# A change to a kernel

A Trainium2 kernel in Tile. Each change is traced through the code before it is run; then its result is given, and at the end why.

## The inputs

From the reference program:

~~~python
D_MODEL = 1024
BATCH = 1
SEQ = 1024
DEPTH = 1
MLA_HEADS = 8
QK_NOPE = 64
QK_ROPE = 32
V_HEAD = 64
Q_LORA = 256
KV_LORA = 128
ROPE_THETA = 10000.0
Q_BLOCK = 128
MLA_WIDTH = MLA_HEADS * V_HEAD
RWKV_HEADS = 8
RWKV_HEAD = 64
RWKV_WIDTH = RWKV_HEADS * RWKV_HEAD
DECAY_LORA = 64
A_LORA = 64
GATE_LORA = 128
GN_EPS = 64e-5
N_BRANCHES = 2
MIX_WIDTH = MLA_WIDTH + RWKV_WIDTH
FFN_HIDDEN = 2816
CONV_WIDTH = 3
NORM_EPS = 1e-6
MLA_COLS = Q_LORA + KV_LORA + QK_ROPE
RWKV_COLS = 3 * RWKV_WIDTH + A_LORA + 2 * DECAY_LORA + 2 * GATE_LORA
GATE_COLS = N_BRANCHES * D_MODEL
IN_COLS = MLA_COLS + RWKV_COLS + GATE_COLS
kernel_name = "hybrid_mla_rwkv7_gated_encoder"
~~~

The reference program's inputs, by name, type and shape:

~~~text
x: float32 [1, 1024, 1024]
positions: int32 [1, 1024]
norm_mix_g: float32 [1, 1024]
w_in: float32 [1, 1024, 4448]
b_gate: float32 [1, 2, 1024]
q_a_norm_g: float32 [1, 256]
kv_a_norm_g: float32 [1, 128]
w_uq: float32 [1, 256, 768]
w_ukv: float32 [1, 128, 1024]
qn_norm_g: float32 [1, 64]
qr_norm_g: float32 [1, 32]
kn_norm_g: float32 [1, 64]
kr_norm_g: float32 [1, 32]
shift_mu: float32 [1, 2, 1984]
w0: float32 [1, 2, 512]
w2: float32 [1, 2, 64, 512]
a0: float32 [1, 512]
a2: float32 [1, 64, 512]
g2: float32 [1, 2, 128, 512]
k_k: float32 [1, 512]
k_a: float32 [1, 512]
r_k: float32 [1, 8, 64]
ln_x_g: float32 [1, 512]
ln_x_b: float32 [1, 512]
w_o: float32 [1, 1024, 1024]
w_merge: float32 [1, 1024, 1024]
norm_ffn_g: float32 [1, 1024]
w_ffn_gate: float32 [1, 1024, 2816]
w_ffn_up: float32 [1, 1024, 2816]
ffn_conv_w: float32 [1, 3, 2816]
ffn_conv_b: float32 [1, 2816]
w_ffn_down: float32 [1, 2816, 1024]
~~~

## The kernel

This version passes the check below. Parts that the changes do not touch are left out, as marked.

~~~python
import math
from contextlib import ExitStack
import numpy as np
import concourse.bass as bass
import concourse.tile as tile
from concourse import mybir
from concourse._compat import with_exitstack
F32 = mybir.dt.float32
R = mybir.dt.float32r
I32 = mybir.dt.int32
AF = mybir.ActivationFunctionType
ALU = mybir.AluOpType
AX_X = mybir.AxisListType.X
PSUM = bass.MemoryType.PSUM
DRAM = bass.MemoryType.DRAM
D = 1024
T = 1024
FFN = 2816
NF = FFN // 128
NCH = 16
C = 64
NPAIR = 4
DECAY = math.exp(-0.5)
GN_EPS = 64e-5
EPS = 1e-6
GROUPS = ((0, 6), (6, 12), (12, 17), (17, 22))
C_ID, C_B64, C_ONE, C_CTR, C_B16, C_MF, C_TI = 0, 128, 256, 384, 512, 640, 768
C_FREQ = 1280
C_EPS = 1281
C_GNE = 1282
C_KKB = 1283
NCONST = 1284
KK_SHIFT = 22
SC_BUFS = 2
NG_A = 8
XORDER = (("w", 0), ("x", 0), ("x", 1), ("w", 1), ("x", 2), ("x", 3), ("m", 0, 0), ("m", 0, 1), ("m", 1, 0), ("m", 1, 1),
          ("m", 0, 2), ("m", 1, 2), ("m", 0, 3), ("m", 1, 3), ("x", 4), ("x", 5), ("x", 6), ("x", 7), ("w", 2),
          *(("m", t, k) for k in range(4, 8) for t in range(2)), *(("m", 2, k) for k in range(8)))
PE_BUFS = 2
PH_BUFS = 5
PL_BUFS = 4
LAG = 4
PROLOGUE = {
    0: ((0, 0, "a0", 9), (0, 0, "a1", 9)), 6: ((0, 0, None, 2),), 7: ((0, 0, None, 2),), 8: ((0, 0, "inv", 9), (0, 1, "b0", 9)),
    10: ((0, 1, "b1", 9),), **{k: ((0, 1, None, 1),) for k in range(14, 20)}, 20: ((0, 1, "sb", 9),), 26: ((0, 0, "u", 9),),
    **{k: ((0, 1, None, 1),) for k in range(28, 32)}, 33: ((1, 0, "a0", 9),),
    38: ((0, 0, "y", 9),), 41: ((0, 0, "t", 9), (1, 0, "a1", 9),),
    **{k: ((1, 0, None, 1),) for k in range(48, 52)}, 52: ((1, 0, "inv", 9),), 60: ((1, 1, "b0", 9),),
}
SLOT = {
    0: ((1, 1, "b1", 9),), **{k: ((1, 1, None, 1),) for k in range(3, 9)}, 9: ((1, 1, "sb", 9),),
    **{k: ((1, 1, None, 1),) for k in range(11, 15)},
    13: ((1, 1, None, 1), (2, 0, "a0", 9), (1, 0, "u", 9)),
    14: ((1, 1, None, 1), (2, 0, "a1", 9),), 15: ((1, 0, "y", 9),), 17: ((1, 0, "t", 9),),
    18: ((2, 0, None, 2),), 19: ((2, 0, None, 2),), 22: ((2, 0, "inv", 9), (2, 1, "b0", 9),),
}
GN_AT = 8
QUOTA = (0.09, 0.205, 0.32, 0.435, 0.55, 0.665, 0.78, 1.0)
CT_BUFS = 2
VSPEC = (
    ("gmix", 8), ("bgate", 16), ("mp", 16), ("mn", 16), ("gqa", 2), ("gkva", 1), ("gqn", 1), ("gkn", 1),
    ("gq1", 1), ("gq2", 1), ("gkr", 1), ("w0f", 4), ("w0b", 4), ("a0", 4), ("kk", 4), ("ka", 4), ("rk", 4),
    ("lng", 4), ("lnb", 4), ("gffn", 8), ("cw0", NF), ("cw1", NF), ("cw2", NF), ("cb", NF),
)
VOFF = {}
_o = 0
for _n, _w in VSPEC:
    VOFF[_n] = _o
    _o += _w
NVEC = _o
T_CQ, T_CKV, T_L1, T_L2, T_GF, T_GB, T_RKV, T_GATE = 0, 2, 3, 4, 5, 6, 7, 19
NT_IN = 35
@with_exitstack
def block_kernel(ctx: ExitStack, tc: tile.TileContext, a):
    nc = tc.nc
    V, S, G = nc.vector, nc.scalar, nc.gpsimd
    mult, add, sub = ALU.mult, ALU.add, ALU.subtract
    H = (slice(0, 64), slice(64, 128))
    NOSYNC = mybir.DependencyInfo(mybir.DependencyClass.NoSync, mybir.DependencyReason.DATA)
    def pool(name, bufs=1, side="left", space=bass.MemoryType.SB):
        return tc.tile_pool(name=name, bufs=bufs, side=side, space=space, reuse_waits="tile")
    def psum(name, bufs=1, side="left"):
        return tc.tile_pool(name=name, bufs=bufs, side=side, space=PSUM, reuse_waits="tile")
    cp = ctx.enter_context(pool("cp"))
    dr = ctx.enter_context(tc.tile_pool(name="dr", bufs=1, space=DRAM))
    SETS = {AF.Exp: "natural_log_exp_and_others", AF.Ln: "natural_log_exp_and_others", AF.Sigmoid: "sigmoid_and_others",
            AF.Tanh: "sigmoid_and_others", AF.Sin: "trig_and_small", AF.Silu: "silu_and_others"}
    cur = {"set": None, "load": None, "group": []}
    def act(out, in_, func, **kw):
        name = SETS.get(func)
        if name is None:
            return S.activation(out, in_, func, **kw)
        if name != cur["set"]:
            ld = S.preload_act_table_set(name)
            for g in cur["group"]:
                tc.add_manual_dep(ld.ins, g.ins.name, NOSYNC, reason="table set order")
            if cur["load"] is not None and not cur["group"]:
                tc.add_manual_dep(ld.ins, cur["load"].ins.name, NOSYNC, reason="table set order")
            cur.update(set=name, load=ld, group=[])
        i = S.activation(out, in_, func, **kw)
        tc.add_manual_dep(i.ins, cur["load"].ins.name, NOSYNC, reason="table set order")
        cur["group"].append(i)
        return i
    cst = cp.tile([128, NCONST], F32, name="cst")
    nc.sync.dma_start(cst, a["consts"])
    vec = cp.tile([128, NVEC], F32, name="vec")
# ... lines 107 to 115 left out
    def vc(name, i=0, rows=slice(0, 128)):
        o = VOFF[name] + i
        return vec[rows, o:o + 1]
    def dt(name, shape):
        return dr.tile(shape, F32, name=name)
    d_gate = [dt(f"d_gate{j}", [128, T]) for j in range(16)]
    d_gl = [dt(f"d_gl{d}", [128, T]) for d in range(2)]
    d_rw = {q: [dt(f"d_{q}{p}", [128, T]) for p in range(NPAIR)]
            for q in ("r", "v", "kk", "x1", "x2", "s0", "s1", "bo")}
    d_qh = [dt(f"d_qh{h}", [96, T]) for h in range(8)]
# ... lines 126 to 131 left out
    d_vl = dt("d_vl", [4, 128, 8, 128])
    d_oa = [dt(f"d_oa{p}", [128, T]) for p in range(NPAIR)]
    d_ob = [dt(f"d_ob{p}", [128, T]) for p in range(NPAIR)]
    def halves(n=T):
        return [slice(i, i + 512) for i in range(0, n, 512)]
    def split(x, hi, lo, eng=None):
        S.copy(hi, x)
        (eng or G).tensor_tensor(out=lo, in0=x, in1=hi.bitcast(F32), op=sub)
    wpool = {}
    def wload(src, n, tag="w"):
        wp = wpool[tag]
        raw = wp.tile([128, n], F32, tag=f"{tag}raw", name=f"{tag}raw")
        nc.sync.dma_start(raw, src)
        hi = wp.tile([128, n], R, tag=f"{tag}hi", name=f"{tag}hi")
        lo = wp.tile([128, n], R, tag=f"{tag}lo", name=f"{tag}lo")
        split(raw, hi, lo)
        return hi, lo
    def mm3(ps, wh, wl, xs, first=True, last=True):
        n = len(xs)
        for k, (xh, xl) in enumerate(xs):
            ws = slice(k * 128, (k + 1) * 128)
            for hs in halves():
                nc.tensor.matmul(ps[:, hs], wh[:, ws], xh[:, hs], start=(first and k == 0), stop=False)
                nc.tensor.matmul(ps[:, hs], wh[:, ws], xl[:, hs], start=False, stop=False)
            for hs in halves():
                nc.tensor.matmul(ps[:, hs], wl[:, ws], xh[:, hs], start=False, stop=(last and k == n - 1))
    def mm32(ps, w, x, first=True, last=True):
        for hs in halves():
            nc.tensor.matmul(ps[:, hs], w, x[:, hs], start=first, stop=last)
    def rsqrt_(out, ss, scale, bias):
        act(out, ss, AF.Ln, scale=scale, bias=bias)
        act(out, out, AF.Exp, scale=-0.5)
    scb_ = ExitStack()
    cbp = scb_.enter_context(pool("cbp"))
    smask = cbp.tile([128, 512], F32, name="smask")
    G.memset(smask, 1.0)
    G.memset(smask.rearrange("p (c t) -> p c t", t=C)[:, :, 0:1], 0.0)
    TTt = [cbp.tile([128, NCH, C], F32, name=f"TT{d}") for d in range(2)]
# ... lines 170 to 176 left out
    rstd = hp.tile([128, T], F32, name="rstd")
    hx = [(hp.tile([128, T], R, name=f"hh{k}"), hp.tile([128, T], R, name=f"hl{k}")) for k in range(8)]
    wpool["w"] = saR.enter_context(pool("wpa", 2, side="right"))
    saL = ExitStack()
    psm = saL.enter_context(psum("psm", 2))
    ap_ = saL.enter_context(pool("ap"))
    cosT, sinT = (ap_.tile([128, T], F32, name=n) for n in ("cosT", "sinT"))
    cqh, cql = (ap_.tile([128, 2, T], R, name=n) for n in ("cqh", "cql"))
    ckh, ckl = (ap_.tile([128, T], R, name=n) for n in ("ckh", "ckl"))
    l1, l2 = (ap_.tile([128, T], F32, name=n) for n in ("l1", "l2"))
    a2w = ap_.tile([128, 512], F32, name="a2w")
    HT = (slice(0, 512), slice(512, 1024))
    def big():
        ps = psA.tile([128, T], F32, tag="b2", name="b2")
        return ps
    def up1():
        return psm.tile([128, 512], F32, tag="up", name="up")
    def ss1():
        return psm.tile([128, 512], F32, tag="ss", name="ss")
    def mmk(outs, wh, wl, x, first, last):
        xh, xl = x
        for o, hs in zip(outs, HT):
            nc.tensor.matmul(o, wh, xh[:, hs], start=first, stop=False)
            nc.tensor.matmul(o, wh, xl[:, hs], start=False, stop=False)
        for o, hs in zip(outs, HT):
            nc.tensor.matmul(o, wl, xh[:, hs], start=False, stop=last)
    cqps = [big(), big()]
    ckps = [up1(), up1()]
    first3 = [[cqps[0][:, hs] for hs in HT], [cqps[1][:, hs] for hs in HT], ckps]
    with pool("xp") as xp:
        xt = [xp.tile([128, T], F32, name=f"xt{k}") for k in range(8)]
        acc = xp.tile([128, T], F32, name="xacc")
        w3 = {}
        def wl3(t):
            w3[t] = wload(a["w_in"][t], 1024)
        def ld(k):
            nc.sync.dma_start(xt[k], a["xT"][k * 128:(k + 1) * 128, :])
            hh, hl = hx[k]
            S.activation(hh, xt[k], AF.Copy, scale=vc("gmix", k))
            V.scalar_tensor_tensor(out=hl, in0=xt[k], scalar=vc("gmix", k), in1=hh.bitcast(F32), op0=mult, op1=sub)
            if k == 0:
                S.activation(acc, xt[0], AF.Square)
            else:
                S.activation(xt[k], xt[k], AF.Square)
                G.tensor_tensor(out=acc, in0=acc, in1=xt[k], op=add)
        def mm(t, k):
            wh, wl = w3[t]
            ws = slice(k * 128, (k + 1) * 128)
            mmk(first3[t], wh[:, ws], wl[:, ws], hx[k], k == 0, k == 7)
        for step in XORDER:
            if step[0] == "w":
                wl3(step[1])
            elif step[0] == "x":
                ld(step[1])
            else:
                mm(step[1], step[2])
        for hs in HT:
            ss = ss1()
            nc.tensor.matmul(ss, ones, acc[:, hs], start=True, stop=True)
            rsqrt_(rstd[:, hs], ss, 1.0 / D, eps)
    tp = saL.enter_context(pool("tp", 3))
    wpool["s"] = saL.enter_context(pool("wps", 2))
    def tt(n, tag="tp", bufs=3, dtype=F32, w=T):
        return tp.tile([128, w], dtype, tag=tag, name=n, bufs=bufs)
    RV = ("rt", "kt", "vt", "at")
    def keep(i, n, dtype=F32):
        return tt(n, RV[i], 1, dtype)
# ... lines 244 to 250 left out
    c0 = ap_.tile([128, 16], F32, name="c0")
    om, on = VOFF["mp"], VOFF["mn"]
    V.tensor_tensor(out=c0, in0=vec[:, om:om + 16], in1=vec[:, on:on + 16], op=add)
    V.tensor_scalar(c0, c0, -1.0, 1.0, op0=mult, op1=add)
    ka1 = ap_.tile([128, 4], F32, name="ka1")
    oka = VOFF["ka"]
    V.tensor_scalar(ka1, vec[:, oka:oka + 4], -1.0, 1.0, op0=mult, op1=add)
    gqs = ap_.tile([128, 3], F32, name="gqs")
    for i, n in enumerate(("gqn", "gq1", "gq2")):
        V.tensor_scalar(gqs[:, i:i + 1], vc(n), 1.0 / math.sqrt(96.0), None, op0=mult)
    def inproj(j, done):
        wh, wl = wload(a["w_in"][j], 1024)
        ps = big()
        for k in range(8):
            ws = slice(k * 128, (k + 1) * 128)
            mmk([ps[:, hs] for hs in HT], wh[:, ws], wl[:, ws], hx[k], k == 0, k == 7)
            if k == 7:
                done(ps)
            yield 1280
    def shift(ps, i, out):
        u = tt("u", "u", 2)
        V.tensor_tensor(out=u, in0=ps, in1=rstd, op=mult)
        S.activation(out, u, AF.Identity, scale=c0[:, i:i + 1])
        V.scalar_tensor_tensor(out=out[:, 1:], in0=u[:, :-1], scalar=vc("mp", i), in1=out[:, 1:], op0=mult, op1=add)
        V.scalar_tensor_tensor(out=out[:, :-1], in0=u[:, 1:], scalar=vc("mn", i), in1=out[:, :-1], op0=mult, op1=add)
    def rotary_tables():
        posi = tp.tile([128, T], I32, tag="tp", name="posi", bufs=3)
        nc.sync.dma_start(posi, a["pos"].to_broadcast([128, T]))
        ang = tt("ang")
        V.tensor_copy(ang, posi)
        V.tensor_scalar(ang, ang, cst[:, C_FREQ:C_FREQ + 1], None, op0=mult)
        magic = 12582912.0
        for dst, off, fin in ((sinT, 0.0, 0.0), (cosT, 0.25, 0.5 * math.pi)):
            kq = tt("kq")
            V.tensor_scalar(kq, ang, 1.0 / (2 * math.pi), off, op0=mult, op1=add)
            V.tensor_scalar(kq, kq, magic, -magic, op0=add, op1=add)
            src = ang
            rest = 2 * math.pi
            for bits in (8, 8, 8, 24):
                if bits == 24:
                    cc = float(np.float32(rest))
                else:
                    m, e = math.frexp(rest)
                    cc = math.ldexp(math.floor(m * 2 ** bits), e - bits)
                rest -= cc
                V.scalar_tensor_tensor(out=dst, in0=kq, scalar=-cc, in1=src, op0=mult, op1=add)
                src = dst
            pi_ = 3.1415925
            if fin:
                V.tensor_scalar(dst, dst, fin, pi_, op0=add, op1=ALU.min)
                V.tensor_scalar(dst, dst, -pi_, None, op0=ALU.max)
            else:
                V.tensor_scalar(dst, dst, pi_, -pi_, op0=ALU.min, op1=ALU.max)
            act(dst, dst, AF.Sin)
    def norm_cq():
        sq = [tt("sq") for _ in range(2)]
        for i in range(2):
            S.activation(sq[i], cqs[i], AF.Square)
        G.tensor_tensor(out=sq[0], in0=sq[0], in1=sq[1], op=add)
        yield 3
        rs = tt("rs")
        for hs in HT:
            ss = ss1()
            nc.tensor.matmul(ss, ones, sq[0][:, hs], start=True, stop=True)
            rsqrt_(rs[:, hs], ss, 1.0 / 256, eps)
        for i in range(2):
            V.scalar_tensor_tensor(out=cqs[i], in0=cqs[i], scalar=vc("gqa", i), in1=rs, op0=mult, op1=mult)
            split(cqs[i], cqh[:, i, :], cql[:, i, :], V)
        yield 1
    def norm_ckv():
        sq = tt("sq")
        S.activation(sq, ckv, AF.Square)
        yield 3
        rs = tt("rs")
        for hs in HT:
            ss = ss1()
            nc.tensor.matmul(ss, ones, sq[:, hs], start=True, stop=True)
            rsqrt_(rs[:, hs], ss, 1.0 / 128, eps)
        V.scalar_tensor_tensor(out=ckv, in0=ckv, scalar=vc("gkva"), in1=rs, op0=mult, op1=mult)
        split(ckv, ckh, ckl, V)
        yield 1
    def key_rope():
        kro = slice(64, 128)
        sq = tt("sqk")
        S.activation(sq[kro, :], l2[kro, :], AF.Square)
        yield 3
        rs = tt("rsk")
        for hs in HT:
            ss = ss1()
            nc.tensor.matmul(ss[kro], cst[kro, C_ONE:C_ONE + 64], sq[kro, hs], start=True, stop=True)
            rsqrt_(rs[kro, hs], ss[kro], 1.0 / 32, eps[kro])
        kr = tt("kr")
        V.scalar_tensor_tensor(out=kr[kro, :], in0=l2[kro, :], scalar=vc("gkr", 0, kro), in1=rs[kro, :], op0=mult, op1=mult)
        yield 1
        A_, B_ = slice(64, 96), slice(96, 128)
        ka, kb = keep(0, "ka"), keep(1, "kb")
        V.tensor_tensor(out=ka[A_, :], in0=kr[A_, :], in1=cosT[A_, :], op=mult)
        V.tensor_tensor(out=kb[A_, :], in0=kr[B_, :], in1=sinT[B_, :], op=mult)
        V.tensor_tensor(out=ka[A_, :], in0=ka[A_, :], in1=kb[A_, :], op=sub)
        V.tensor_tensor(out=ka[B_, :], in0=kr[B_, :], in1=cosT[B_, :], op=mult)
        V.tensor_tensor(out=kb[B_, :], in0=kr[A_, :], in1=sinT[A_, :], op=mult)
        V.tensor_tensor(out=ka[B_, :], in0=ka[B_, :], in1=kb[B_, :], op=add)
        krh, krl = keep(2, "krh", R), keep(3, "krl", R)
        split(ka[kro, :], krh[kro, :], krl[kro, :], V)
        for dst, src in ((d_krh, krh), (d_krl, krl)):
            nc.sync.dma_start(dst[0:16, :], src[64:80, :].bitcast(F32))
            nc.sync.dma_start(dst[16:32, :], src[96:112, :].bitcast(F32))
        yield 0
    def up(ps, wh, wl, xs, hs):
        n = len(xs)
        for k, (xh, xl) in enumerate(xs):
            ws = slice(k * 128, (k + 1) * 128)
            nc.tensor.matmul(ps, wh[:, ws], xh[:, hs], start=(k == 0), stop=False)
            nc.tensor.matmul(ps, wh[:, ws], xl[:, hs], start=False, stop=False)
            nc.tensor.matmul(ps, wl[:, ws], xh[:, hs], start=False, stop=(k == n - 1))
    cqx = [(cqh[:, i, :], cql[:, i, :]) for i in range(2)]
    ckx = [(ckh, ckl)]
    def hnorm(sq, wts, n, ps, gains, outs):
        ss = ss1()
        nc.tensor.matmul(ss, wts, sq, start=True, stop=True)
        rs = tt("rsh", "hs", 4, w=512)
        rsqrt_(rs, ss, 1.0 / n, eps)
        for p_, g, o in zip(ps, gains, outs):
            V.scalar_tensor_tensor(out=o, in0=p_, scalar=g, in1=rs, op0=mult, op1=mult)
    def mla_nope(j, isq):
        xs, src, g, dh, dl = ((cqx, "w_uq", gqs[:, 0:1], d_qh, d_ql), (ckx, "w_uk", vc("gkn"), d_kh, d_kl))[0 if isq else 1]
        wh, wl = wload(a[src][j], 128 * len(xs), "s")
        i0 = 0 if isq else 1
        hi, lo = keep(i0, "hi", R), keep(2 + i0, "lo", R)
        for hs in HT:
            ps = up1()
            up(ps, wh, wl, xs, hs)
            sq = tt("sqh", "hs", 4, w=512)
            S.activation(sq, ps, AF.Square)
            yield 2
            o = tt("oh", "hs", 4, w=512)
            hnorm(sq, b64, 64.0, [ps], [g], [o])
            split(o, hi[:, hs], lo[:, hs], V)
            yield 1
        for dst, src in ((dh, hi), (dl, lo)):
            for i in range(2):
                nc.sync.dma_start(dst[2 * j + i][0:64, :], src[64 * i:64 * i + 64, :].bitcast(F32))
    def mla_rope():
        ws = [wload(a["w_uq"][4 + i], 256, "s") for i in range(2)]
        hi, lo = keep(0, "hi", R), keep(1, "lo", R)
        hi2, lo2 = keep(2, "hi2", R), keep(3, "lo2", R)
        for hs in HT:
            sqs, pss = [], []
            for i in range(2):
                ps = up1()
                up(ps, *ws[i], cqx, hs)
                sq = tt("sqh", "hs", 4, w=512)
                S.activation(sq, ps, AF.Square)
                sqs.append(sq)
                pss.append(ps)
            G.tensor_tensor(out=sqs[0], in0=sqs[0], in1=sqs[1], op=add)
            yield 3
            q1, q2 = (tt("q", "hs", 4, w=512) for _ in range(2))
            hnorm(sqs[0], b16, 32.0, pss, [gqs[:, 1:2], gqs[:, 2:3]], [q1, q2])
            for x, y, op, h_, l_ in ((q1, q2, sub, hi, lo), (q2, q1, add, hi2, lo2)):
                t = tt("t", "ht", 2, w=512)
                o = tt("o", "ht", 2, w=512)
                V.tensor_tensor(out=o, in0=x, in1=cosT[:, hs], op=mult)
                G.tensor_tensor(out=t, in0=y, in1=sinT[:, hs], op=mult)
                V.tensor_tensor(out=o, in0=o, in1=t, op=op)
                split(o, h_[:, hs], l_[:, hs], V)
            yield 2
        for half, (h_, l_) in enumerate(((hi, lo), (hi2, lo2))):
            for dst, src in ((d_qh, h_), (d_ql, l_)):
                for h in range(8):
                    nc.sync.dma_start(dst[h][64 + 16 * half:80 + 16 * half, :], src[16 * h:16 * h + 16, :].bitcast(F32))
    def mla_v():
        raw = tt("uvraw", "tp", 3, w=512)
        nc.sync.dma_start(raw, a["w_uv"])
        wh, wl = (tt(n, "ht", 2, R, w=512) for n in ("uvh", "uvl"))
        split(raw, wh, wl)
        for kt in range(8):
            if kt % 2 == 0:
                hi, lo = keep(kt // 2 % 2, "vhi", R), keep(2 + kt // 2 % 2, "vlo", R)
            ps = up1()
            ks = slice(kt * 128, (kt + 1) * 128)
            nc.tensor.matmul(ps, ckh[:, ks], wh, start=True, stop=False)
            nc.tensor.matmul(ps, ckl[:, ks], wh, start=False, stop=False)
            nc.tensor.matmul(ps, ckh[:, ks], wl, start=False, stop=True)
            js = HT[kt % 2]
            S.copy(hi[:, js], ps)
            V.tensor_tensor(out=lo[:, js], in0=ps, in1=hi[:, js].bitcast(F32), op=sub)
            for dst, src in ((d_vh, hi), (d_vl, lo)):
                nc.sync.dma_start(dst[:, :, kt, :].rearrange("a p c -> p a c"),
                                  src[:, js].bitcast(F32).rearrange("p (a c) -> p a c", a=4))
            yield 0
    rkv = {}
    def rw_done(p, q):
        def done(ps):
            t = keep(q, "rkv"[q] + "t")
            shift(ps, 4 + 4 * q + p, t)
            if q != 1:
                nc.sync.dma_start(d_rw["rkv"[q]][p], t)
            rkv[p, q] = t
        return done
    def rw_prep(p):
        cs = slice(p * 128, (p + 1) * 128)
        w2b = tp.tile([64, 128], F32, tag="w2b", name="w2b", bufs=2)
        nc.sync.dma_start(w2b, a["w_l2"][:, cs])
        at = keep(3, "at")
        for dst, wt, src, bias, key in (
            (at, a2w[0:64, cs], l1[0:64, :], vc("a0", p), None),
            (None, a2w[64:128, cs], l1[64:128, :], vc("w0f", p), "s0"),
            (None, w2b, l2[0:64, :], vc("w0b", p), "s1"),
        ):
            if dst is None:
                dst = tt("sg")
            for hs in HT:
                ps = up1()
                nc.tensor.matmul(ps, wt, src[:, hs], start=True, stop=True)
                act(dst[:, hs], ps, AF.Sigmoid, bias=bias)
                yield 0
            if key:
                nc.sync.dma_start(d_rw[key][p], dst)
        while (p, 1) not in rkv:
            yield 0
        kt = rkv[p, 1]
        sq = tt("sq")
        S.activation(sq, kt, AF.Square, scale=vc("kk", p))
        kf = tt("kf")
        S.activation(kf, at, AF.Identity, scale=vc("ka", p), bias=ka1[:, p:p + 1])
        G.tensor_tensor(out=kf, in0=kf, in1=kt, op=mult)
        for h in range(2):
            nc.sync.dma_start(d_rw[("x2", "x1")[h]][p][H[h], :], kf[H[h], :])
        yield 4
        nr = tt("nr")
        for hs in HT:
            ss = ss1()
            nc.tensor.matmul(ss, b64, sq[:, hs], start=True, stop=True)
            V.tensor_scalar(nr[:, hs], ss, 1e-24, None, op0=ALU.max)
        act(nr, nr, AF.Ln, scale=float(2.0 ** KK_SHIFT))
        act(nr, nr, AF.Exp, scale=-0.5, bias=kkb)
        V.scalar_tensor_tensor(out=nr, in0=kt, scalar=vc("kk", p), in1=nr, op0=mult, op1=mult)
        nc.sync.dma_start(d_rw["kk"][p], nr)
        V.scalar_tensor_tensor(out=at, in0=at, scalar=-1.0, in1=nr, op0=mult, op1=mult)
        for h in range(2):
            nc.sync.dma_start(d_rw[("x1", "x2")[h]][p][H[h], :], at[H[h], :])
        yield 0
        while (p, 0) not in rkv:
            yield 0
        rk = kf
        V.scalar_tensor_tensor(out=rk, in0=rkv[p, 0], scalar=vc("rk", p), in1=kf, op0=mult, op1=mult)
        yield 3
        while (p, 2) not in rkv:
            yield 0
        bo = tt("bo")
        for hs in HT:
            bs = ss1()
            nc.tensor.matmul(bs, b64, rk[:, hs], start=True, stop=True)
            V.tensor_tensor(out=bo[:, hs], in0=bs, in1=rkv[p, 2][:, hs], op=mult)
            yield 0
        nc.sync.dma_start(d_rw["bo"][p], bo)
    def gate_done(j, gp):
        def done(ps):
            for hs in HT:
                gt = gp.tile([128, 512], F32, tag="gt", name="gt", bufs=1)
                V.tensor_tensor(out=gt, in0=ps[:, hs], in1=rstd[:, hs], op=mult)
                nc.sync.dma_start(d_gate[j][:, hs], gt)
        return done
    def gates_gen(j, gp):
        yield from inproj(T_GATE + j, gate_done(j, gp))
    def l1_done(ps):
        shift(ps, 0, l1)
        act(l1[64:128, :], l1[64:128, :], AF.Tanh)
    def l2_done(ps):
        shift(ps, 1, l2)
        act(l2[0:64, :], l2[0:64, :], AF.Tanh)
    def gl_done(d):
        def done(ps):
            gl = tt("gl")
            shift(ps, 2 + d, gl)
            act(gl, gl, AF.Sigmoid)
            nc.sync.dma_start(d_gl[d], gl)
        return done
    def weave(bg, threads, live):
        threads = [t if isinstance(t, tuple) else (False, t) for t in threads]
        run, k = [], 0
        def part():
            while len(run) < live and threads and not (run and threads[0][0]):
                run.append([0, threads.pop(0)[1]])
            for e in run:
                if e[0] <= k:
                    x = next(e[1], None)
                    run.remove(e)
                    if x is not None:
                        e[0] = k + x + 1
                        run.append(e)
                    return True
            return False
        for gen in bg:
            for _ in gen:
                k += 1
                part()
        while run or threads:
            k += 1
            part()
    weave([inproj(T_L2, l2_done), inproj(T_L1, l1_done)], [norm_cq(), norm_ckv()], 1)
    rotary_tables()
    weave([gates_gen(j, tp) for j in range(NG_A)],
          [mla_nope(j, i) for j in range(NPAIR) for i in (True, False)] + [mla_v(), key_rope(), (True, mla_rope())], 2)
    for p in range(NPAIR):
        bg = [inproj(T_RKV + 3 * p + q, rw_done(p, q)) for q in (1, 0, 2)]
        if p == NPAIR - 1:
            bg += [inproj(T_GF + d, gl_done(d)) for d in range(2)]
        weave(bg, [rw_prep(p)], 1)
    saL.close()
    sb = ExitStack()
    pw = sb.enter_context(psum("pw"))
    wk = sb.enter_context(pool("wk"))
    def v3(t):
        return t.rearrange("p (c t) -> p c t", t=C)
    def scb():
        return pw.tile([128, 512], F32, tag="sc", name="sc", bufs=SC_BUFS)
    def ctb():
        return pw.tile([128, 2, C], F32, tag="ct", name="ct", bufs=CT_BUFS)
    DS = (slice(0, 8), slice(8, 16))
    mk = cst[:, C_MF:C_MF + 128]
    mo = mk[:, None, :].to_broadcast([128, 4, 128])
    state = {}
    def half(src):
        t = wk.tile([128, 512], F32, tag="ld", name="ld", bufs=4)
        nc.sync.dma_start(t, src)
        return t
    def dirs(d, t):
        return v3(t if d == 0 else t[:, ::-1])
    def prep_a(p, w, n, q):
        hts = (HT[w], HT[1 - w])
        Pp = wk.tile([128, NCH, C + 1], F32, tag="Pp", name="Pp")
        iP = wk.tile([128, NCH, C], F32, tag="iP", name="iP")
        pin, pex, last = Pp[:, :, 1:65], Pp[:, :, 0:64], Pp[:, :, 64:65]
        G.memset(Pp[:, :, 0:1], 1.0)
        for d in range(2):
            sg = half(d_rw[f"s{d}"][p][:, hts[d]])
            t = sg if d == 0 else sg[:, ::-1]
            V.tensor_tensor_scan(t, smask, t, 0.0, mult, add)
            act(pin[:, DS[d]], dirs(d, sg), AF.Exp, scale=-DECAY)
            act(iP[:, DS[d]], dirs(d, sg), AF.Exp, scale=DECAY)
        pcs = wk.tile([128, NCH], F32, tag="pcs", name="pcs", bufs=3)
        V.tensor_copy(pcs[:, :, None], last)
        q.update(pin=pin, pcs=pcs)
        yield "a0", 0
        BK = wk.tile([128, NCH, 128], F32, tag="BK", name="BK")
        AXk = wk.tile([128, NCH, C], F32, tag="AXk", name="AXk")
# ... lines 599 to 603 left out
        NM = wk.tile([128, NCH, C], F32, tag="NM", name="NM")
        for c0_ in (0, 8):
            ps = scb()
            p3 = ps.rearrange("p (c t) -> p c t", t=C)
            for c in range(8):
                for h, hs in enumerate(H):
                    nc.tensor.matmul(p3[hs, c, :], BK[hs, c0_ + c, H[h]], AXk[hs, c0_ + c, :], start=True, stop=True)
                if c == 3:
                    yield "nm", 650
# ... lines 613 to 615 left out
        dn = dr.tile([2, 2, NCH, 32, 32], F32, tag="dn", name="dn", bufs=2)
# ... lines 617 to 620 left out
        IN = wk.tile([128, 32, 32], F32, tag="iP", name="IN")
# ... lines 622 to 624 left out
        Ti = wk.tile([128, 32, 16], F32, tag="Ti", name="Ti")
        S.copy(Ti, cst[:, C_TI:C_TI + 512].rearrange("p (t j) -> p t j", j=16))
        for s in range(31):
            nt, nj = 31 - s, s // 2 + 1
            tm = wk.tile([128, 32, 16], F32, tag="tm", name="tm")
            t = V.tensor_tensor(out=tm[:, 0:nt, 0:nj], in0=IN[:, s, s + 1:32][:, :, None].to_broadcast([128, nt, nj]),
                            in1=Ti[:, s, 0:nj][:, None, :].to_broadcast([128, nt, nj]), op=mult)
            if s == 0 and "dve" in state:
                tc.add_manual_dep(t.ins, state["dve"].ins.name, NOSYNC, reason="after the recurrence's step")
            V.tensor_tensor(out=Ti[:, s + 1:32, 0:nj], in0=Ti[:, s + 1:32, 0:nj], in1=tm[:, 0:nt, 0:nj], op=add)
        Tq = wk.tile([128, 16, 32], F32, tag="tm", name="Tq")
        S.copy(Tq, Ti.rearrange("p t j -> p j t"))
        dT = dr.tile([2, 2, 16, 2 * NCH, 32], F32, tag="dT", name="dT", bufs=2)
        dU = dr.tile([2, 32, 2 * NCH, 16], F32, tag="dU", name="dU", bufs=2)
# ... lines 639 to 645 left out
        TT = TTt[n % 2]
        U = wk.tile([128, 2, NCH, 16], F32, tag="Ti", name="U")
# ... lines 648 to 654 left out
        Y = wk.tile([128, NCH, 32], F32, tag="tm", name="Y")
        ps = scb()
        p3 = ps.rearrange("p (c q j) -> p c q j", q=2, j=16)
        for c in range(NCH):
            for h in range(2):
                ia, ib = slice(h * 64, h * 64 + 32), slice(h * 64 + 32, h * 64 + 64)
                nc.tensor.matmul(p3[ib, c], NM[ia, c, 32:64], U[ia, :, c, :], start=True, stop=True)
        for h in range(2):
            ib = slice(h * 64 + 32, h * 64 + 64)
            for i in range(2):
                (S.copy if i else V.tensor_copy)(Y[ib].rearrange("p c (j q) -> p c j q", q=2)[:, :, :, i], p3[ib, :, i, :])
        yield "y", 1300
        ps = scb()
        p3 = ps.rearrange("p (c t) -> p c t", t=32)
        for c in range(NCH):
            for h in range(2):
                ia, ib = slice(h * 64, h * 64 + 32), slice(h * 64 + 32, h * 64 + 64)
                nc.tensor.matmul(p3[ia, c], Y[ib, c, :], TT[ib, c, 32:64], start=True, stop=True)
        for h in range(2):
            ia = slice(h * 64, h * 64 + 32)
            (S.copy if h else V.tensor_copy)(TT[ia, :, 32:64], p3[ia])
        q.update(TT=TT)
        yield "t", 1300
    def prep_b(p, w, n, q):
        hts = (HT[w], HT[1 - w])
        rr = [half(d_rw["r"][p][:, hts[d]]) for d in range(2)]
        yield "b0", 0
        own = wk1_[0] if n % 2 else wk0
        AXk, BK = q["AXk"], q["BK"]
        AXr = own.tile([128, NCH, C], F32, tag="AXr", name="AXr")
        for d in range(2):
            V.tensor_tensor(out=AXr[:, DS[d]], in0=dirs(d, rr[d]), in1=q["pin"][:, DS[d]], op=mult)
        vv = own.tile([128, 2, 512], F32, tag="vv", name="vv")
# ... lines 688 to 690 left out
        Er = own.tile([128, NCH, 2, C], F32, tag="Er", name="Er")
        for c0_ in (0, 8):
            p3 = [scb().rearrange("p (c t) -> p c t", t=C) for _ in H]
            for c in range(8):
                for j in range(2):
                    for h, hs in enumerate(H):
                        js = H[j ^ h]
                        nc.tensor.matmul(p3[h][js, c, :], BK[hs, c0_ + c, js], AXr[hs, c0_ + c, :], start=True, stop=True)
            for h in range(2):
                V.tensor_tensor(out=Er[:, c0_:c0_ + 8, h, :], in0=p3[h], in1=mk[:, None, 64:128].to_broadcast([128, 8, C]), op=mult)
            yield "er", 1300
        Ek = own.tile([128, NCH, 2, C], F32, tag="Ek", name="Ek")
        for h, hs in enumerate(H):
            nc.sync.dma_start(Ek[hs, :, h, :], AXk[hs])
        for c0_ in (0, 8):
            ps = scb()
            p3 = ps.rearrange("p (c t) -> p c t", t=C)
            for c in range(8):
                for h, hs in enumerate(H):
                    nc.tensor.matmul(p3[H[1 - h], c, :], BK[hs, c0_ + c, H[1 - h]], AXk[hs, c0_ + c, :], start=True, stop=True)
                if c == 3:
                    yield "ak", 650
# ... lines 713 to 720 left out
        BT = own.tile([128, NCH, 128], F32, tag="BT", name="BT")
# ... lines 722 to 729 left out
    def each():
        return [(d, hs) for d in range(2) for hs in H]
    def chain(w, q, osb):
# ... lines 733 to 735 left out
        def new_rr():
            return wk.tile([128, 2, 2, 2, C], F32, tag="RR", name="RR", bufs=2)
        def values(i, RR):
            ps = scb()
            p3 = ps[:, 0:128].rearrange("p (d v) -> p d v", d=2)
            for d in range(2):
                for h in range(2):
                    nc.tensor.matmul(p3[H[1 - h], d, :], vv[:, d, i * 64:(i + 1) * 64], ctr[:, H[h]], start=(d == 0), stop=(d == 1))
            for h in range(2):
                S.copy(RR[H[1 - h], :, h, :, :], p3[H[1 - h], :, None, :].to_broadcast([64, 2, 2, C]))
        def chunk_out(i, first, RR):
            ct = ctb()
            for d in range(2):
                for h, hs in enumerate(H):
                    nc.tensor.matmul(ct[hs, d, :], RR[:, d, h, 1, :], Er[:, 8 * d + i, h, :], start=(d == 0),
                                     stop=(first and d == 1))
            if not first:
                for d in range(2):
                    for h, hs in enumerate(H):
                        nc.tensor.matmul(ct[hs, d, :], RR[hs, d, h, 0, :], AXr[hs, 8 * d + i, :], start=False, stop=(d == 1))
            S.copy(osb[:, :, i * 64:(i + 1) * 64], ct)
        RR = state["RR"] if w else new_rr()
        values(0, RR)
        yield 0
        for i in range(8):
            fin = w == 1 and i == 7
            first = w == 0 and i == 0
            ct = ctb()
            for d in range(2):
                for h, hs in enumerate(H):
                    ks = H[1 - h] if first else slice(0, 128)
                    nc.tensor.matmul(ct[hs, d, :], Ek[ks, 8 * d + i, h, :], RR[ks, d, h, 0, :], start=(d == 0), stop=(d == 1))
            rh = wk.tile([128, 2, C], F32, tag="rh", name="rh", bufs=2)
            S.copy(rh, ct)
            if o_late is not None:
                chunk_out(*o_late)
            if not first and not fin:
                sm = wk.tile([128, 2, C], F32, tag="sm", name="sm", bufs=2)
# ... lines 774 to 782 left out
            if fin:
                break
            nxt = new_rr()
            if i < 7:
# ... lines 787 to 792 left out
            for h, hs in enumerate(H):
                if first:
                    V.tensor_copy(nxt[hs, :, h, 0, :], ct[hs])
                else:
                    V.tensor_tensor(out=nxt[hs, :, h, 0, :], in0=ct[hs], in1=sm[hs], op=add)
            RR = nxt
# ... lines 799 to 803 left out
    def gnorm(p, w, osb):
        if w == 0:
            state["ob"] = wk.tile([128, T], F32, tag="ob", name="ob")
        ob = state["ob"]
        for d in range(2):
            hs = HT[w ^ d]
            g2 = wk.tile([128, 128], F32, tag="g2", name="g2")
            nc.sync.dma_start(g2, a["g2"][:, d, p * 128:(p + 1) * 128])
            bo = wk.tile([128, 512], F32, tag="gbo", name="gbo")
            nc.sync.dma_start(bo, d_rw["bo"][p][:, hs])
            gl = wk.tile([128, 512], F32, tag="ggl", name="ggl")
            nc.sync.dma_start(gl, d_gl[d][:, hs])
            sq = wk.tile([128, 512], F32, tag="gy", name="gsq", bufs=2)
            S.activation(sq, osb[:, d, :], AF.Square)
            yield 0
            ps = scb()
            nc.tensor.matmul(ps, b64, sq, start=True, stop=True)
            rs = wk.tile([128, 512], F32, tag="grs", name="grs")
            rsqrt_(rs, ps, 1.0 / 64, gneps)
            V.scalar_tensor_tensor(out=rs, in0=osb[:, d, :], scalar=vc("lng", p), in1=rs, op0=mult, op1=mult)
            y = wk.tile([128, 512], F32, tag="gy", name="gy", bufs=2)
            V.scalar_tensor_tensor(out=y, in0=rs if d == 0 else rs[:, ::-1], scalar=vc("lnb", p), in1=bo, op0=add, op1=add)
            yield 853
            ps = scb()
            nc.tensor.matmul(ps, g2, gl, start=True, stop=True)
            if w == 0:
                V.tensor_tensor(out=ob[:, hs], in0=ps, in1=y, op=mult)
            else:
                V.tensor_tensor(out=y, in0=ps, in1=y, op=mult)
                G.tensor_tensor(out=ob[:, hs], in0=ob[:, hs], in1=y, op=add)
# ... lines 834 to 837 left out
    wk1_ = []
    units = [(p, w) for p in range(NPAIR) for w in range(2)]
    qs_ = [{} for _ in units]
    preps = [(prep_a(p, w, n, qs_[n]), prep_b(p, w, n, qs_[n])) for n, (p, w) in enumerate(units)]
    def advance(n, part, until=None, count=1):
        cost = 0
        while n < 8 and count > 0:
            x = next(preps[n][part], None)
            if x is None:
                break
            if x[1]:
                count -= 1
            cost += x[1]
            if x[0] == until:
                break
        return cost
    with pool("gp", 1, side="right") as gp:
        def rest_of_gates():
            for j in range(NG_A, 16):
                yield from gates_gen(j, gp)
        for k, _ in enumerate(rest_of_gates()):
            for n, part, until, count in PROLOGUE.get(k, ()):
                advance(n, part, until, count)
    saR.close()
    pv = sb.enter_context(psum("pv", 1, "right"))
    wk1_.append(sb.enter_context(pool("wk1", side="right")))
    at = sb.enter_context(pool("at", side="right"))
    vh, vl = (at.tile([128, 8, 192], R, name=f"v{x}") for x in "hl")
    qk = [(at.tile([128, T], R, name=f"qh{i}"), at.tile([128, T], R, name=f"kh{i}")) for i in range(2)]
    ql, kl = at.tile([128, T], R, name="ql"), at.tile([128, T], R, name="kl")
# ... lines 868 to 881 left out
    def maxima(h):
        qh, kh = qk[h % 2]
        mx2 = at.tile([128, 8, 2], F32, tag="mx2", name="mx2", bufs=2)
        for qt in range(8):
            for i2, hs in enumerate(halves()):
                ps = pv.tile([128, 512], F32, tag="st", name="mxp", bufs=3)
                nc.tensor.matmul(ps, qh[0:96, qt * 128:(qt + 1) * 128], kh[0:96, hs], start=True, stop=True)
                V.tensor_reduce(out=mx2[:, qt, i2:i2 + 1], in_=ps, axis=AX_X, op=ALU.max)
                yield 213
        mx = at.tile([128, 8], F32, tag="mx", name="mx", bufs=2)
        V.tensor_tensor(out=mx, in0=mx2[:, :, 0], in1=mx2[:, :, 1], op=ALU.max)
        yield 0
        pm = pv.tile([128, 512], F32, tag="st", name="pm", bufs=3)
        nc.tensor.transpose(pm[0:8, 0:128], mx, ident)
        mr = at.tile([8, 128], R, tag="mr", name="mr", bufs=2)
        S.activation(mr, pm[0:8, 0:128], AF.Copy, scale=-1.0)
        dm = dr.tile([8, 128], F32, tag="dm", name="dm", bufs=2)
# ... lines 899 to 901 left out
    def load_h(h):
        qh, kh = qk[h % 2]
        nc.sync.dma_start(qh[0:96, :].bitcast(F32), d_qh[h])
        nc.sync.dma_start(kh[0:64, :].bitcast(F32), d_kh[h])
    def load_l(h, part):
        hs = HT[part]
        nc.sync.dma_start(ql[0:96, hs].bitcast(F32), d_ql[h][:, hs])
        nc.sync.dma_start(kl[0:64, hs].bitcast(F32), d_kl[h][:, hs])
    def load_v(p, part):
        ks = slice(4 * part, 4 * part + 4)
        for dst, src in ((vh, d_vh), (vl, d_vl)):
            for i in range(2):
                nc.sync.dma_start(dst[:, ks, 128 * i:128 * i + 64].bitcast(F32), src[p, :, ks, 64 * i:64 * i + 64])
    def attention():
        load_h(0)
        yield 0
        yield from maxima(0)
        for part in range(2):
            load_l(0, part)
            load_v(0, part)
        late = []
        po = {}
        def values(h, q2, kt, ph, pl):
# ... lines 925 to 928 left out
            if kt == 0:
                po[0] = pv.tile([128, 512], F32, tag="pv", name="po")
            nc.tensor.matmul(po[0], vh[:, kt, vs], ph, start=(kt == 0), stop=False)
            nc.tensor.matmul(po[0], vh[:, kt, vs], pl, start=False, stop=False)
            nc.tensor.matmul(po[0], vl[:, kt, vs], ph, start=False, stop=(kt == 7))
            if kt == 7:
                pc = at.tile([128, 512], F32, tag="pc", name="pc")
                S.copy(pc, po[0])
                rc = at.tile([128, 512], F32, tag="rc", name="rc")
# ... lines 938 to 940 left out
                nc.sync.dma_start(d_oa[p][own, qs], pc[own, :])
            if i == 1 and q2 == 1 and kt % 4 == 3 and p < NPAIR - 1:
                load_v(p + 1, kt // 4)
        for h in range(8):
            qh, kh = qk[h % 2]
            nxt = maxima(h + 1) if h < 7 else iter(())
            done = 0
            for q2 in range(2):
                qs = HT[q2]
                for kt in range(8):
                    ks = slice(kt * 128, (kt + 1) * 128)
                    ps = pv.tile([128, 512], F32, tag="st", name="st", bufs=3)
                    nc.tensor.matmul(ps, kh[:, ks], qh[:, qs], start=True, stop=False)
                    nc.tensor.matmul(ps, kh[:, ks], ql[:, qs], start=False, stop=False)
                    nc.tensor.matmul(ps, kl[:, ks], qh[:, qs], start=False, stop=True)
                    pe = at.tile([128, 512], F32, tag="pe", name="pe", bufs=PE_BUFS)
                    act(pe, ps, AF.Exp)
                    ph = at.tile([128, 512], R, tag="ph", name="ph", bufs=PH_BUFS)
                    S.copy(ph, pe)
                    pl = at.tile([128, 512], R, tag="pl", name="pl", bufs=PL_BUFS)
                    G.tensor_tensor(out=pl, in0=pe, in1=ph.bitcast(F32), op=sub)
                    if q2 == 1 and kt % 4 == 3 and h < 7:
                        load_l(h + 1, kt // 4)
                    cost = 640
                    late.append((h, q2, kt, ph, pl))
                    step = q2 * 8 + kt
                    if step == 0 and h < 7:
                        load_h(h + 1)
                    while done < min(18, 18 * (step - 3) // 9):
                        cost += next(nxt, 0)
                        done += 1
                    yield cost
                    if len(late) > LAG:
                        values(*late.pop(0))
                        yield 640
        while late:
            values(*late.pop(0))
            yield 640
    att = attention()
    ATT = 16 * 213 + 213 + 8 * 16 * 1280 + 7 * 17 * 213
    gn = None
    sent = 0.0
    for u, (p, w) in enumerate(units):
        osb = wk.tile([128, 2, 512], F32, tag="osb", name="osb", bufs=2)
        quota = ATT * QUOTA[u]
        spent = 0.0
        total = quota - sent + (4 * 853 if gn else 0) + (4 * 860 + 4 * 650 + 4 * 430 + 2600 if u < 7 else 0) + (4 * 650 if u < 6 else 0)
        for k, _ in enumerate(chain(w, qs_[u], osb)):
            for dn_, part, until, count in SLOT.get(k, ()):
                spent += advance(u + dn_, part, until, count)
            if gn and k >= GN_AT:
                spent += next(gn, None) or 0
            while spent < total * (k + 1) / 24 and sent < quota:
                x = next(att, None)
                if x is None:
                    break
                sent += x
                spent += x
# ... lines 999 to 1001 left out
        gn = gnorm(p, w, osb)
        next(gn)
    for _ in att:
        next(gn, None)
    for _ in gn:
        pass
# ... lines 1008 to 1012 left out
    def big4():
        return psc.tile([128, T], F32, tag="b4", name="b4")
    xp2 = ctx.enter_context(pool("xp2"))
    x2 = xp2.tile([128, 8, T], F32, name="x2")
    for j in range(8):
        nc.sync.dma_start(x2[:, j, :], a["xT"][j * 128:(j + 1) * 128, :])
    with ExitStack() as sc2:
        op = sc2.enter_context(pool("op", side="right"))
        oh = op.tile([128, 8, T], R, name="oh")
        ol = op.tile([128, 8, T], R, name="ol")
        yp = sc2.enter_context(pool("yp", side="right"))
        yh = yp.tile([128, 8, T], R, name="yh")
        yl = yp.tile([128, 8, T], R, name="yl")
        for i in range(8):
            t = yp.tile([128, T], F32, tag="gt0", name="ld")
            nc.sync.dma_start(t, (d_oa + d_ob)[i])
            split(t, oh[:, i, :], ol[:, i, :], V)
        for j in range(8):
            acc = []
            for br in range(2):
# ... lines 1033 to 1035 left out
                gt = yp.tile([128, T], F32, tag=f"gt{br}", name=f"gt{br}")
                nc.sync.dma_start(gt, d_gate[8 * br + j])
                act(gt, gt, AF.Sigmoid, bias=vc("bgate", 8 * br + j))
                V.tensor_tensor(out=gt, in0=ps, in1=gt, op=mult)
                acc.append(gt)
            V.tensor_tensor(out=acc[0], in0=acc[0], in1=acc[1], op=add)
            split(acc[0], yh[:, j, :], yl[:, j, :], V)
# ... lines 1043 to 1048 left out
    h2h = h2p.tile([128, 8, T], R, name="h2h")
    h2l = h2p.tile([128, 8, T], R, name="h2l")
    fp = ctx.enter_context(pool("fp", side="right"))
    ss = big4()
    for k in range(8):
        sq = fp.tile([128, T], F32, tag="f0", name="sq2", bufs=2)
        S.activation(sq, x2[:, k, :], AF.Square)
        mm32(ss, ones, sq, k == 0, k == 7)
    rs = fp.tile([128, T], F32, tag="f1", name="rs2", bufs=2)
    rsqrt_(rs, ss, 1.0 / D, eps)
    for k in range(8):
        xn = fp.tile([128, T], F32, tag="f0", name="xn2", bufs=2)
# ... lines 1061 to 1063 left out
    sh = fp.tile([128, 6, T], R, name="sh")
    sl = fp.tile([128, 6, T], R, name="sl")
    for gi, (f0, f1) in enumerate(GROUPS):
        for f in range(f0, f1):
# ... lines 1068 to 1073 left out
            cv = fp.tile([128, T], F32, tag="f0", name="cv", bufs=2)
# ... lines 1075 to 1077 left out
            sg = fp.tile([128, T], F32, tag="f1", name="sg2", bufs=2)
# ... lines 1079 to 1082 left out
        for j in range(8):
# ... lines 1084 to 1086 left out
            V.tensor_tensor(out=x2[:, j, :], in0=ps, in1=x2[:, j, :], op=add)
            if gi == len(GROUPS) - 1:
                nc.sync.dma_start(a["outT"][j * 128:(j + 1) * 128, :], x2[:, j, :])
def _consts():
# ... lines 1091 to 1111 left out
def _tiles(w):
    k, n = w.shape
    return np.ascontiguousarray(w.reshape(k // 128, 128, n // 128, 128).transpose(2, 1, 0, 3).reshape(n // 128, 128, k))
def _cols(v):
    return np.asarray(v).reshape(-1, 128).T
def _layout(x):
# ... lines 1118 to 1124 left out
    for p in range(4):
        for q in range(3):
            blocks.append(w[:, m0 + q * 512 + p * 128:m0 + q * 512 + (p + 1) * 128])
    blocks.append(w[:, m0 + 1984:])
    win = _tiles(np.concatenate(blocks, 1))
    uq = g["w_uq"][0].reshape(256, 8, 96)
# ... lines 1131 to 1134 left out
    def sh(m):
        l2 = np.concatenate([m[1664:1728], z])
        t = [m[1536:1664], l2, m[1728:1856], m[1856:1984]]
        return np.stack(t + [m[i * 128:(i + 1) * 128] for i in range(12)], 1)
    kr = g["kr_norm_g"][0]
    z16v = np.zeros(16, f)
    vals = {
        "gmix": _cols(g["norm_mix_g"][0]), "bgate": _cols(g["b_gate"][0].reshape(-1)), "mp": sh(mu[0]), "mn": sh(mu[1]),
        "gqa": _cols(g["q_a_norm_g"][0]), "gkva": _cols(g["kv_a_norm_g"][0]),
        "gqn": _cols(np.tile(g["qn_norm_g"][0], 2)), "gkn": _cols(np.tile(g["kn_norm_g"][0], 2)),
        "gq1": _cols(np.tile(g["qr_norm_g"][0][:16], 8)), "gq2": _cols(np.tile(g["qr_norm_g"][0][16:], 8)),
# ... lines 1146 to 1161 left out
def kernel(**inputs):
    import concourse.bacc as bacc
    from concourse.bass_utils import run_bass_kernel_spmd
    arrays = {k: np.ascontiguousarray(v) for k, v in _layout(inputs).items()}
    nc = bacc.Bacc("TRN2", target_bir_lowering=False, num_devices=1)
    aps = {n: nc.dram_tensor(n, v.shape, mybir.dt.from_np(v.dtype), kind="ExternalInput").ap() for n, v in arrays.items()}
    aps["outT"] = nc.dram_tensor("outT", (D, T), F32, kind="ExternalOutput").ap()
    with tile.TileContext(nc, schedule_with_timeline_sim=True) as tc:
        block_kernel(tc, aps)
    r = run_bass_kernel_spmd(nc, [arrays], core_ids=[0])
    return np.ascontiguousarray(r.results[0]["outT"].T)[None]
~~~

## The check

Each version is built for the chip and then run in the instruction-level simulator with its race detector on. The run must end, and the outputs must be finite and agree with the reference within bounds. A version can fail by a data race, a semaphore race, a deadlock, NaN or inf, wrong values, a read of memory that it has not written, or a refusal by the build. The simulator fills memory that was never written with NaN and refuses most reads of bytes that still belong to an earlier tile. Tile gives a tile its slot at its first write; tiles of one tag take their slots in the order in which the code first writes them, while other ready work may be reordered; a deadlock over slots is found when the kernel is built. The race detector takes semaphore waits and drains, with what follows from them, as order. Queue order serves between TensorE's matmuls and transposes, except in the row-tile case below; on another engine it does not order a compute instruction's write after an earlier compute instruction's read, whatever the distance. It also counts as data races, when nothing orders them, two engines on one PSUM bank and 32-partition quadrant, reads included; two matmuls from different row tiles of one tiling mode into one bank and quadrant; and two Pool instructions in which different Q7 cores both read or both write the same 16 partitions, the cores being counted from each operand's start partition. A wait on an engine's compute instruction covers its earlier compute instructions. Most reads of SBUF or PSUM bytes last written under another tensor's name are refused, padding included.

## Change 1, to the kernel above

~~~diff
--- before.py
+++ after.py
@@ -32,7 +32,7 @@
 NCONST = 1284
 KK_SHIFT = 22
 SC_BUFS = 2
-NG_A = 8
+NG_M, NG_A = 7, 8
 XORDER = (("w", 0), ("x", 0), ("x", 1), ("w", 1), ("x", 2), ("x", 3), ("m", 0, 0), ("m", 0, 1), ("m", 1, 0), ("m", 1, 1),
           ("m", 0, 2), ("m", 1, 2), ("m", 0, 3), ("m", 1, 3), ("x", 4), ("x", 5), ("x", 6), ("x", 7), ("w", 2),
           *(("m", t, k) for k in range(4, 8) for t in range(2)), *(("m", 2, k) for k in range(8)))
@@ -295,6 +295,7 @@
                 rest -= cc
                 V.scalar_tensor_tensor(out=dst, in0=kq, scalar=-cc, in1=src, op0=mult, op1=add)
                 src = dst
+                yield 1
             pi_ = 3.1415925
             if fin:
                 V.tensor_scalar(dst, dst, fin, pi_, op0=add, op1=ALU.min)
@@ -302,6 +303,7 @@
             else:
                 V.tensor_scalar(dst, dst, pi_, -pi_, op0=ALU.min, op1=ALU.max)
             act(dst, dst, AF.Sin)
+            yield 0
     def norm_cq():
         sq = [tt("sq") for _ in range(2)]
         for i in range(2):
@@ -527,37 +529,35 @@
             act(gl, gl, AF.Sigmoid)
             nc.sync.dma_start(d_gl[d], gl)
         return done
-    def weave(bg, threads, live):
-        threads = [t if isinstance(t, tuple) else (False, t) for t in threads]
-        run, k = [], 0
-        def part():
-            while len(run) < live and threads and not (run and threads[0][0]):
-                run.append([0, threads.pop(0)[1]])
-            for e in run:
-                if e[0] <= k:
-                    x = next(e[1], None)
-                    run.remove(e)
-                    if x is not None:
-                        e[0] = k + x + 1
-                        run.append(e)
-                    return True
-            return False
+    run, todo = [], []
+    clock = [0]
+    def part(live):
+        k = clock[0] = clock[0] + 1
+        while len(run) < live and todo and not (run and todo[0][0]):
+            run.append([0, todo.pop(0)[1]])
+        for e in run:
+            if e[0] <= k:
+                x = next(e[1], None)
+                run.remove(e)
+                if x is not None:
+                    e[0] = k + x + 1
+                    run.append(e)
+                break
+    def weave(bg, threads, live=2):
+        todo.extend(t if isinstance(t, tuple) else (False, t) for t in threads)
         for gen in bg:
             for _ in gen:
-                k += 1
-                part()
-        while run or threads:
-            k += 1
-            part()
-    weave([inproj(T_L2, l2_done), inproj(T_L1, l1_done)], [norm_cq(), norm_ckv()], 1)
-    rotary_tables()
-    weave([gates_gen(j, tp) for j in range(NG_A)],
-          [mla_nope(j, i) for j in range(NPAIR) for i in (True, False)] + [mla_v(), key_rope(), (True, mla_rope())], 2)
+                part(live)
+    weave([inproj(T_L2, l2_done), inproj(T_L1, l1_done)], [norm_cq(), norm_ckv()], 2)
+    weave([inproj(T_GF + d, gl_done(d)) for d in range(2)] + [gates_gen(j, tp) for j in range(NG_M)],
+          [mla_nope(j, i) for j in range(NPAIR) for i in (False, True)] + [rotary_tables(), mla_v(), key_rope(), (True, mla_rope())])
+    while run or todo:
+        part(2)
     for p in range(NPAIR):
-        bg = [inproj(T_RKV + 3 * p + q, rw_done(p, q)) for q in (1, 0, 2)]
-        if p == NPAIR - 1:
-            bg += [inproj(T_GF + d, gl_done(d)) for d in range(2)]
-        weave(bg, [rw_prep(p)], 1)
+        weave([inproj(T_RKV + 3 * p + q, rw_done(p, q)) for q in (1, 0, 2)], [(True, rw_prep(p))])
+    weave([gates_gen(j, tp) for j in range(NG_M, NG_A)], [])
+    while run or todo:
+        part(2)
     saL.close()
     sb = ExitStack()
     pw = sb.enter_context(psum("pw"))
~~~

### Trace

1. The hunks, in order.
 - Constants: `NG_M, NG_A = 7, 8` replaces `NG_A = 8`.
 - `rotary_tables`: `yield 1` after each of four reduction steps and `yield 0` after each `AF.Sin`. It becomes a generator. It touches tag "tp" (posi, ang, kq; bufs 3), `sinT` and `cosT`.
 - `weave`: `run`, `todo` and `clock` become shared, and the drain at the end of each weave goes.
 - Weave 1 runs `norm_cq` and `norm_ckv` with live 2.
 - Weave 2 gets the two `gl_done` projections and seven gates in the background. `mla_nope` takes False first, and rotary joins the threads. An explicit drain follows.
 - The four `rw_prep` weaves carry over without a drain. The gate with j=7 and a final drain come after them.

2. Names and coverage. The `rotary_tables()` call now sits in the thread list, so its body does run. Gates: `range(NG_M)` is 0..6, `range(NG_M, NG_A)` is 7, `range(NG_A, 16)` is 8..15, so all sixteen `d_gate` are written. `d_gl[0]` and `d_gl[1]` come from weave 2. `part` is rebound later by `for n, part, until, count in PROLOGUE...`, in the same function scope that `weave` closes over. The last `weave` and `part(2)` calls are before that loop, so nothing calls the rebound name.

3. Scheduler rule. `e[0] = k + x + 1`: a yield of x at trip k makes a thread ready at k+x+1. One thread steps per trip, and a stepped thread moves to the end. A tag can deadlock if more tiles are live in code order than it has bufs, or if a new tile is written in code before the last reader of the tile whose only slot it needs.

4. Weave 1, 16 background yields. `norm_cq` steps at trips 1, 5, 7; `norm_ckv` at 2, 6, 8. Tag "tp": trip 1 takes sq0 and sq1, and the Pool add is sq1's last use. Trip 2 takes the ckv square. Does trip 5's `rs` lack a slot? Live then are sq0, the ckv square and rs: three of three. At trip 6 sq0 and the first rs are dead, leaving the square and the second rs. Fits. The creation of `cqs` and `ckv` is left out. The old `norm_cq` already held two of the three "tp" slots while both `cqs` and `ckv` awaited use, so they likely lie in other tags, and their last readers now come no later than before. Both threads are gone by trip 8, ahead of the first `keep` in weave 2.

5. Weave 2, trips counted from 1, 9*8 = 72 background yields. An `mla_nope` yields 2, 1, 2, 1. The first of a pair steps at 1, 4, 6, 9, 11 and its partner at 2, 5, 7, 10, 12. The next pair starts at 13, so pairs stay in step; four pairs use 48 trips.
 - `keep`: False has tags "kt" and "at", True has "rt" and "vt". A pair never shares a one-slot tag.
 - "hs": at trip 4, sqA, sqB, rsA and oA make four of four. At trip 5 only B's three are live.
 - "up": A holds one and B one. A's next is at trip 6, after its old one is read at 4. Two of two.
 - "sraw"/"shi"/"slo": two weights live, two slots.
 - `gl` takes "tp" at 8 and 16, where no thread holds "tp".

6. Does rotary overrun "tp" beside its neighbour, or does a reader precede the tables?
 Rotary steps at 49, 51, 53, 55 and at 57, where Sin of `sinT` is issued. `mla_v` steps at 50, 52, 54, 56, 58. Rotary goes on at 59, 61, 63, 65 and finishes `cosT` at 67. `mla_v` steps at 60, 62, 64 and ends at 66.
 "tp": at 49 posi, ang, kq (three; posi dies at the copy). At 50 ang, kq, uvraw: three, and uvraw dies in `split`. At 59 the second kq joins ang, two. `mla_v` holds both "ht" slots and rotary uses none.
 `key_rope` enters the list at 67, but rotary stands first and steps there, emitting the last reads of ang and kq. `key_rope` steps at 68 (sqk), 72 (rsk, kr) and 74, where it reads `cosT` and `sinT`. Both were written at 57 and 67. Rotary ends at 69. The dangerous combination ang + kq + sqk + rsk, four tiles for three slots, does not arise.

7. `mla_rope` carries True, so it waits for an empty `run`. `key_rope` ends at 75, `mla_rope` starts at 76 in the explicit drain, and it has "hs", "ht", "up" and all four `keep` tags alone. `mla_v`'s tiles in those tags ended at 66, before `key_rope` took them at 74. No late reader remains.

8. The `rw_prep` weaves without a drain. Suspicion: does `rw_done(p+1, q)` write a one-slot `keep` tile while `rw_prep(p)` still has to read the old one? Each weave has 24 trips; `rkv[p,1]`, `[p,0]` and `[p,2]` appear just before trips 8, 16 and 24.
 p=0: trips 1..6 sigmoids, 7 waits, 8 sq and kf (`yield 4`), 13 nr, 14 and 15 wait, 16 rk (`yield 3`), 20..23 wait, 24 bo first half. It spills over: trip 1 of the next weave does the second half and trip 2 the DMA and the end.
 The spill reads `rkv[0,2]` at trip 1; `rkv[1,2]` takes tag "vt" only at trip 24. It does not read "kt" or "at".
 p=1: True holds it until `run` is empty, so it starts at trip 3. Trips 3..8 sigmoids, 9 sq and kf, 14 nr with the last "kt" read, 15 wait, 16 rk, 20..23 wait, 24 bo. From there it is identical, so the delay does not grow for p=2, 3. "kt" is rewritten at the next trip 8, after its last read at 14. "rt" is rewritten at 16, after its read at the previous 16. `at` is last used at 14 and rewritten at the next trip 3.

9. "tp" in that stretch: sq, kf and nr at 13/14 make three. Then kf as rk and bo make two. After the spill ends at trip 2, the next sg comes at trip 5. The `gl` tiles no longer fall here. The last gate uses "gt", and for p=3 it covers the two remaining steps. The drain then empties everything before `saL.close()`, so `bo` for p=3 is stored.

10. Table sets: each new load depends on the previous group and each activation on its own load, all earlier in code. Interleaving Sin, Ln/Exp and Sigmoid adds loads but no backward edge. Square, Copy and Identity carry no set; the Trainium skill describes such cheap functions as filler present in every set.

11. Hardware rules: no operand shape, engine or partition start changes, and no tile grows, so space is unchanged. The new code orders are covered by Tile's tracked dependences, because every read is still emitted after its write.

12. Weighing. The riskiest new accesses are `rw_prep(p)` spilling into the next weave and `key_rope` reading the tables. The first closes by `(True, rw_prep(p))` with "vt" rewritten only at trip 24; the second by rotary's finish at 67 against the read at 74. No fault was found on the printed lines. The forecast is a pass, with left-out lines as the remaining doubt.

Verdict before the run: it passes the check (chance of passing: 90 in 100).

### Result

The version passed the check.

## Why change 1 passed

A near version deadlocked:

~~~text
DeadlockException: Deadlock detected!
Tile w2b_2352 (needed by I-2353, InstDMACopy from kernel.py::456) is waiting for a slot of tag 'w2b' (without tag= or offset=, a tile's tag is its name) of pool 'tp' (bufs=2); all of that tag's slots are held by w2b_1942, w2b_2140.
Tile kb_1665 (needed by I-1667, InstTensorTensor from kernel.py::350) is waiting for a slot of tag 'kt' of pool 'tp' (bufs=1); all of that tag's slots are held by kt_1627.
Tile rt_1751 (needed by I-1754, InstActivation from kernel.py::273) is waiting for a slot of tag 'rt' (without tag= or offset=, a tile's tag is its name) of pool 'tp' (bufs=1); all of that tag's slots are held by ka_1664.
[cut]
~~~

From that version to this one:

~~~diff
--- before.py
+++ after.py
@@ -33,5 +33,5 @@
 KK_SHIFT = 22
 SC_BUFS = 2
-NG_A = 8
+NG_M, NG_A = 7, 8
 XORDER = (("w", 0), ("x", 0), ("x", 1), ("w", 1), ("x", 2), ("x", 3), ("m", 0, 0), ("m", 0, 1), ("m", 1, 0), ("m", 1, 1),
           ("m", 0, 2), ("m", 1, 2), ("m", 0, 3), ("m", 1, 3), ("x", 4), ("x", 5), ("x", 6), ("x", 7), ("w", 2),
@@ -550,11 +550,11 @@
                 part(live)
     weave([inproj(T_L2, l2_done), inproj(T_L1, l1_done)], [norm_cq(), norm_ckv()], 2)
-    weave([gates_gen(j, tp) for j in range(NG_A)],
+    weave([inproj(T_GF + d, gl_done(d)) for d in range(2)] + [gates_gen(j, tp) for j in range(NG_M)],
           [mla_nope(j, i) for j in range(NPAIR) for i in (False, True)] + [rotary_tables(), mla_v(), key_rope(), (True, mla_rope())])
+    while run or todo:
+        part(2)
     for p in range(NPAIR):
-        bg = [inproj(T_RKV + 3 * p + q, rw_done(p, q)) for q in (1, 0, 2)]
-        if p == NPAIR - 1:
-            bg += [inproj(T_GF + d, gl_done(d)) for d in range(2)]
-        weave(bg, [(True, rw_prep(p))])
+        weave([inproj(T_RKV + 3 * p + q, rw_done(p, q)) for q in (1, 0, 2)], [(True, rw_prep(p))])
+    weave([gates_gen(j, tp) for j in range(NG_M, NG_A)], [])
     while run or todo:
         part(2)
~~~

The easiest break was the one-slot tags "rt", "kt", "vt" and "at", shared by the attention threads and by `rw_done` and `rw_prep`. The line that keeps them apart is the new `while run or todo:` / `part(2)` before the `rw_prep` loop.

In the near version weave 2 had 64 background yields and no drain. `key_rope`, stepping at 68, 72 and 74, fell inside the first RKV weave. There `rw_done(0, 1)` wrote `kt` just before trip 72. `kb` in `key_rope` needed that slot at trip 74, but the later readers of `kt` are in `rw_prep(0)`, queued behind `key_rope` and `mla_rope`. The message says so: `kb_1665` waits for tag 'kt', held by `kt_1627`, and `rt_1751` waits behind `ka_1664`. The `w2b` wait is likely downstream.

Moving the two gate-LoRA projections in and one gate out gives 72 yields, which alone is not enough. `mla_rope` starts at 76 and first writes `lo`, in "kt", at 80, with its DMA reads at 90, while `rw_done(0, 1)` would write `kt` just before 80, with later readers in `rw_prep(0)`, queued behind `mla_rope` (not run). With the drain all these reads are emitted first.

The rule, from the message and the stated tile behaviour: one tag's tiles get slots in code order, and a slot is freed only after its last reader.

On a chip. No chip run of this version is shown, and a pass in the simulator leaves that open.

The trace in hindsight. Steps 7 and 8 decided it. Step 7 notes that `mla_rope` runs "in the explicit drain" with the keep tags alone, but the collision with `rw_done` was never asked; step 12 names the `rw_prep` spill and the table reads instead, so the main protection was only half credited.

Step 6 is false in "emitting the last reads of ang and kq" at 67: `ang` is last read at 59 and `kq` at 65; trip 67 only clamps and issues Sin.

The step 4 slots for `cqs` and `ckv` rested on left-out lines. Step 10 stretched the filler functions to Square, which the page does not list. The pass settles the slot doubts of steps 4, 8 and 9 for the build.

To carry over. When interleaved emission threads lose their per-phase drain, check each one-slot tag shared across phases: a read of the old tile that is emitted after the next phase writes its tile can deadlock the build, as when it is queued behind work that needs the new tile; emitting every read of the old tile first, or a drain between them, avoids that.
